# A change to a kernel

A Trainium2 kernel in Tile. Each change is traced through the code before it is run; then its result is given, and at the end why.

## The inputs

From the reference program:

~~~python
D_MODEL = 1024
BATCH = 1
SEQ = 256
DEPTH = 1
DEC_BATCH = 1
DEC_SEQ = 32
PAST_LEN = 256
CHUNK = 64
A_HEADS = 4
A_HEAD_DIM = 256
A_WIDTH = A_HEADS * A_HEAD_DIM
B_HEADS = 8
B_HEAD_DIM = 128
B_WIDTH = B_HEADS * B_HEAD_DIM
IDX_HEADS = 8
IDX_DIM = 64
TOPK_MAX = 256
Q_BLOCK = 16
N_BUCKETS = 32
MAX_DISTANCE = 128
LN_EPS = 1e-5
HEAD_NORM_EPS = 1e-6
DN_ALPHA = (2 * DEPTH) ** 0.25
DN_BETA = (8 * DEPTH) ** -0.25
COL_SIZES = (A_WIDTH, A_WIDTH, A_WIDTH, A_WIDTH, A_WIDTH, A_HEADS, A_HEADS,
             B_WIDTH, B_WIDTH, B_WIDTH, B_WIDTH, IDX_HEADS * IDX_DIM, IDX_DIM, IDX_HEADS,
             D_MODEL, D_MODEL)
IN_COLS = sum(COL_SIZES)
kernel_name = 'hybrid_mlstm_dsa_stream_step'
_drawn_inputs = setup_inputs
def setup_inputs(seed: int = 0) -> dict:
    key = jax.random.key(seed)
    ks = jax.random.split(key, 20)
    nrm = lambda i, shape: jax.random.normal(ks[i], shape, jnp.float32)
    return {
        'x_prompt': nrm(0, (BATCH, SEQ, D_MODEL)),
        'x_sample': nrm(1, (DEC_BATCH, DEC_SEQ, D_MODEL)),
        'cache_k': nrm(2, (DEC_BATCH, PAST_LEN, B_HEADS, B_HEAD_DIM)),
        'cache_v': nrm(3, (DEC_BATCH, PAST_LEN, B_HEADS, B_HEAD_DIM)),
        'cache_idx_k': nrm(4, (DEC_BATCH, PAST_LEN, IDX_DIM)),
        'state_C': nrm(5, (DEC_BATCH, A_HEADS, A_HEAD_DIM, A_HEAD_DIM)) * 0.1,
        'state_n': nrm(6, (DEC_BATCH, A_HEADS, A_HEAD_DIM)) * 0.5,
        'state_m': nrm(7, (DEC_BATCH, A_HEADS)),
        'w_in': nrm(8, (D_MODEL, IN_COLS)) * (D_MODEL ** -0.5),
        'b_gates': jnp.concatenate([0.1 * nrm(9, (A_HEADS,)),
                                    jnp.linspace(3.0, 6.0, A_HEADS, dtype=jnp.float32) + 0.01 * nrm(10, (A_HEADS,))]),
        'a_norm_g': 1.0 + 0.01 * nrm(11, (A_WIDTH,)),
        'w_out_a': nrm(12, (A_WIDTH, D_MODEL)) * (A_WIDTH ** -0.5) * DN_BETA,
        'w_out_b': nrm(13, (B_WIDTH, D_MODEL)) * (B_WIDTH ** -0.5) * DN_BETA,
        'w_o': nrm(14, (D_MODEL, D_MODEL)) * (D_MODEL ** -0.5) * DN_BETA,
        'rel_bias': 0.2 * nrm(15, (N_BUCKETS, B_HEADS)),
        'ln_g': 1.0 + 0.01 * nrm(16, (D_MODEL,)),
        'ln_b': 0.01 * nrm(17, (D_MODEL,)),
    }
def setup_inputs(seed=0):
    import zlib
    import numpy as np
    out = dict(_drawn_inputs(seed))
    spreads = {}
    factors = {'cache_k': 4.35,
     'cache_v': 3.473,
     'cache_idx_k': 3.929,
     'a_norm_g': 8.0,
     'w_out_b': 2.891,
     'rel_bias': 8.0,
     'ln_g': 5.714,
     'ln_b': 5.743}
    for name, (base, spread) in spreads.items():
        noise = np.random.default_rng([zlib.crc32(name.encode()), seed]).standard_normal(out[name].shape)
        drawn = base * np.exp(spread * noise) if base else spread * noise
        out[name] = __import__('jax').numpy.asarray(drawn.astype(out[name].dtype))
    for name, factor in factors.items():
        out[name] = (out[name] * factor).astype(out[name].dtype)
    return out
~~~

## The kernel

This version passes the check below. Parts that the changes do not touch are left out, as marked.

~~~python
from collections import defaultdict
from contextlib import ExitStack
import numpy as np
import concourse.bass as bass
import concourse.tile as tile
from concourse import mybir
from concourse._compat import with_exitstack
F32 = mybir.dt.float32
F32R = mybir.dt.float32r
BF = mybir.dt.bfloat16
AF = mybir.ActivationFunctionType
OP = mybir.AluOpType
# ... lines 13 to 15 left out
D = 1024
TP = 256
TS = 32
T = TP + TS
KT = D // 128
AH, AD = 4, 256
# ... lines 22 to 27 stand in the diff
HEAD_EPS = 1e-6
NREL = 576
REL0 = 287
MASK = -1e30
NOT_ADMISSIBLE = -3.0e38
TAKEN = -3.39e38
TAKEN_LIMIT = -3.2e38
SIZES = [("qa", 1024), ("ka", 1024), ("va", 1024), ("oa", 1024), ("za", 1024), ("ia", 4), ("fa", 4),
         ("qb", 1024), ("kb", 1024), ("vb", 1024), ("zb", 1024), ("qi", 512), ("ki", 64), ("wi", 8),
         ("ga", 1024), ("gb", 1024)]
START = {}
# ... lines 39 to 59 left out
ORDER = tile_order()
NT = len(ORDER)
POS = {t: i for i, t in enumerate(ORDER)}
def ap_of(t, offset, dims):
    return bass.AP(tensor=t.tensor, offset=t.offset + offset, ap=dims)
@with_exitstack
def body(ctx, tc, a, o):
    nc = tc.nc
    pe, act, dve, pool, sp = nc.tensor, nc.scalar, nc.vector, nc.gpsimd, nc.sync
    P = ctx.enter_context(tc.tile_pool(name="keep", bufs=1))
# ... lines 70 to 72 left out
    def sb(name, shape, dt=F32, tag=None, bufs=1):
        return P.tile(shape, dt, name=name, tag=tag or name, bufs=bufs)
    def bank(name, n=512):
        return ps.tile([128, 512], F32, name=name, tag="side", bufs=6)
    jobs = defaultdict(list)
    procs = []
    def at(slot, fn, *args):
        jobs[slot].append((fn, args))
    def start(slot, gen):
        at(slot, procs.append, gen)
    store, lazy = {}, {}
# ... lines 84 to 156 stand in the diff
        pe.matmul(pa[:8, :512], lhsT=relb, rhs=oneh[:, :512], start=True, stop=True)
        pb = bank("rb1")
# ... lines 159 to 180 stand in the diff
    gnat = sb("gnat", [128, 2, 3, 4])
# ... lines 182 to 196 stand in the diff
        store["ig"], store["z"] = ig, z
        act.activation(ig, p[64:68, :T], AF.Identity, bias=small[:, 0:1])
        act.activation(z, p[96:100, :T], AF.Identity, bias=small[:, 1:2])
        start(cur[0] + 1, gates())
        start(cur[0] + 1, index_weights())
        at(cur[0] + 3, lambda: sp.dma_start(o["idx_k"], kiT[0:64]))
    def index_weights():
        sm = store["sm"]
        p = bank("wn_p")
# ... lines 206 to 213 left out
        for i in range(4):
            dve.tensor_copy(ws[32 * i:32 * i + 32], wn[:TS, 2, 2 * i:2 * i + 2])
    def gates():
        ig, z = store["ig"], store["z"]
        t = [store["gt"][:, 2 + i] for i in range(4)]
        ones = store["gt"][:, 6]
        dve.memset(ones, 1.0)
        dve.scalar_tensor_tensor(t[0], z, -1.0, z, op0=OP.mult, op1=OP.max)
        yield
# ... lines 223 to 229 stand in the diff
        dve.tensor_scalar(t[2], t[1], 1.0 / 17.0, None, op0=OP.mult)
        for k in range(7, 0, -1):
            dve.scalar_tensor_tensor(t[2], t[2], 1.0 / (2 * k + 1), t[1], op0=OP.add, op1=OP.mult)
            if k % 3 == 0:
                yield
        dve.scalar_tensor_tensor(t[2], t[2], 1.0, t[0], op0=OP.add, op1=OP.mult)
# ... lines 236 to 238 left out
        dve.scalar_tensor_tensor(lf, t[2], -2.0, t[0], op0=OP.mult, op1=OP.add)
# ... lines 240 to 257 left out
        wst = sb("wsr", [4, T], tag="sg", bufs=3)
        act.activation(emn, m, AF.Exp, scale=-1.0)
# ... lines 260 to 268 left out
        for q, src in enumerate((g, emn, wst)):
# ... lines 270 to 273 left out
            pe.transpose(p[:TS, c:c + 4], src[:, TP:T], ident[:4, :4])
        dve.tensor_copy(gnat, p[:, 0:24].rearrange("p (a b c) -> p a b c", a=2, b=3))
        for h in range(AH):
            dve.tensor_copy(gns[32 * h:32 * h + 32], p[:TS, 24 + h:36:4])
        yield
        pb = bank("dec_p")
        pe.matmul(pb[:, 0:4], lhsT=ones[:, :128], rhs=dg, start=True, stop=True)
        for h in range(AH):
            pe.matmul(pb[:, 4 + 32 * h:36 + 32 * h], lhsT=sel[:, h], rhs=ums, start=True, stop=True)
# ... lines 283 to 304 stand in the diff
        srel = [sb(f"srel{i}", [128, T], tag="ba", bufs=2) for i in range(2)]
        for par in range(2):
            q = bank(f"ixs{par}")
# ... lines 308 to 357 stand in the diff
        for i in range(4):
            dve.tensor_scalar(mks[32 * i:32 * i + 32], accs, TAKEN_LIMIT, MASK, op0=OP.is_gt, op1=OP.mult)
        yield
        for h in range(0, 8, 2):
            dve.tensor_tensor(bm[:, h:h + 2], bm[:, h:h + 2], mk[:, None, :].to_broadcast([128, 2, 384]), OP.add)
# ... lines 363 to 368 stand in the diff
    cv = sb("cv", [128, 2, D], tag="cv")
    obT = qbT
# ... lines 371 to 378 stand in the diff
        for b in range(2):
            pe.transpose(p[:, 128 * b:128 * b + 128], vt[:, 128 * b:128 * b + 128], ident)
# ... lines 381 to 390 stand in the diff
            pe.matmul(q[32 * i:32 * i + 32, 0:256], lhsT=qbT[:, h, TP:T], rhs=lazy["ckT"][:, h], start=True, stop=True)
            pe.matmul(q[32 * i:32 * i + 32, 256:T], lhsT=qbT[:, h, TP:T], rhs=kbT[:, h, TP:T], start=True, stop=True)
        lg = sb(f"lgs{g}", [128, 384], tag="lg", bufs=3)[:, :T]
        st = sb(f"sts{g}", [128, 4], tag="st", bufs=3)
        dve.scalar_tensor_tensor(lg, q[:, :T], scale, bms[:, g], op0=OP.mult, op1=OP.add)
        dve.tensor_reduce(st[:, 0:1], lg, axis=AX.X, op=OP.max, negate=True)
        act.activation(lg, lg, AF.Exp, bias=st[:, 0:1], accum_out=st[:, 2:3])
        dve.reciprocal(st[:, 1:2], st[:, 2:3])
        dve.tensor_scalar(lg, lg, st[:, 1:2], None, op0=OP.mult)
        yield
        yield
        p = bank(f"aspt{g}")
        for b in range(2):
            pe.transpose(p[:, 128 * b:128 * b + 128], lg[:, 128 * b:128 * b + 128], ident)
# ... lines 405 to 421 stand in the diff
        for i, s in enumerate(parts):
            act.activation(lg[:, s], lg[:, s], AF.Exp, bias=st[:, i:i + 1], accum_out=st[:, 4 + i:5 + i])
        yield
        dve.reciprocal(st[:, 2:4], st[:, 4:6])
        for i, s in enumerate(parts):
# ... lines 427 to 435 stand in the diff
        q = bank(f"av{h}")
        pe.matmul(q[:, 0:256], lhsT=vn[:, 0, c], rhs=pt[:, 0:256], start=True, stop=False)
        pe.matmul(q[:, 128:256], lhsT=vn[:, 1, c], rhs=pt[:, 256:384], start=False, stop=True)
        i = 32 * (h % 4)
        pt = psT[h // 4]
        pe.matmul(q[:, 256:T], lhsT=cv[:, 0, c], rhs=pt[:, i:i + 32], start=True, stop=False)
        pe.matmul(q[:, 256:T], lhsT=cv[:, 1, c], rhs=pt[:, 128 + i:160 + i], start=False, stop=False)
        pe.matmul(q[:, 256:T], lhsT=vn[:TS, 2, c], rhs=pt[:TS, 256 + i:288 + i], start=False, stop=True)
# ... lines 444 to 454 stand in the diff
        for c, n, l, r in ((0, 256, slice(0, 128), slice(0, 256)), (256, 128, slice(128, 256), slice(128, 256))):
            for kd in range(2):
                pe.matmul(s[:, c:c + n], lhsT=kaT[:, 2 * h + kd, l], rhs=qaT[:, 2 * h + kd, r],
                          start=(kd == 0), stop=(kd == 1))
        sw = sb(f"sw{h}", [128, 384], tag="sw", bufs=2)
        dve.tensor_tensor(sw, s[:, 0:384], wmat[:, h], OP.mult)
        yield
        swh = sb(f"swh{h}", [128, 384], F32R, tag="lg", bufs=3)
# ... lines 463 to 493 stand in the diff
            first, last = sb_ == 0, sb_ == lb
            c = slice(c, c + 128)
            pe.matmul(num[lb][:, :258], lhsT=swh[:, c], rhs=v1h[:, sb_], start=first, stop=False)
            pe.matmul(num[lb][:, :258], lhsT=swh[:, c], rhs=v1l[:, sb_], start=False, stop=False)
# ... lines 498 to 515 stand in the diff
            c = slice(128 * vb, 128 * vb + 128)
            for b in range(2):
                pe.transpose(p[:, 128 * b:128 * b + 128], hn[:, b, c], ident)
            ba = sb(f"ba{h}{vb}", [128, TP], tag="ba", bufs=2)
            j = 2 * h + vb
# ... lines 521 to 526 stand in the diff
            lazy["bal"] = sb("bal", [128, 8, T], F32R, tag="a6")
        return lazy["bah"], lazy["bal"]
    def head_norm(h, num, emn, **kw):
        n = len(num)
        bs = sb(f"bs{h}", [128, n, 6], tag="bs", bufs=2)
        ag = sb(f"ag{h}", [128, n, 2], tag="ag", bufs=2)
        dd = sb(f"dd{h}", [128, n, 2], tag="dd", bufs=2)
        hn = sb(f"hn{h}", [128, n, 256], **kw)
# ... lines 535 to 544 left out
        for b in range(n):
            dve.tensor_scalar(hn[:, b], num[b][:, 0:256], ag[:, b, 0:1], dd[:, b, 1:2],
                              op0=OP.subtract, op1=OP.mult)
        return hn
    def mlstm_sample():
        stC = lazy["stC"]
        q3 = qaT[:, :, TP:T]
        s = bank("ss")
        for h in range(AH):
# ... lines 554 to 562 stand in the diff
        for h in range(AH):
            r = slice(32 * h, 32 * h + 32)
            dve.tensor_tensor(sw[r, r], s[r, 0:TS], wms[r], OP.mult)
        qs = sb("qs", [128, 8, TS])
        for h in range(AH):
            dve.tensor_tensor(qs[:, 2 * h:2 * h + 2], q3[:, 2 * h:2 * h + 2],
                              qscale[:, h:h + 1, :].to_broadcast([128, 2, TS]), OP.mult)
# ... lines 570 to 585 stand in the diff
            for h in range(AH):
                pe.matmul(num[32 * h:32 * h + 32, :257], lhsT=qs[:, 2 * h + kd], rhs=stC[:, h, kd],
# ... lines 588 to 606 stand in the diff
        bah, bal = branch_a()
        p = bank("hts")
        for vb in range(2):
            pe.transpose(p[:, 128 * vb:128 * vb + 128], hn[:, 0, 128 * vb:128 * vb + 128], ident)
        ba = sb("bas", [128, 2, 4, TS], tag="ba", bufs=2)
        for vb in range(2):
            dve.tensor_tensor(ba[:, vb], p[:, 128 * vb:128 * vb + 128].rearrange("p (h t) -> p h t", h=4),
                              GT[:, vb:8:2, TP:T], OP.mult)
            act.copy(bah[:, vb:8:2, TP:T], ba[:, vb])
            dve.tensor_tensor(bal[:, vb:8:2, TP:T], ba[:, vb], bah[:, vb:8:2, TP:T].bitcast(F32), OP.subtract)
    mhalf = sb("mhalf", [128, 3])
    at(20, lambda: dve.memset(mhalf, -0.5))
    tmp_sig = {}
    def evac(t, p):
        n, j = ORDER[t]
        q = p[:, :T]
# ... lines 623 to 631 stand in the diff
                at(t + 3, lambda: sp.dma_start(o["k"], kbT))
# ... lines 633 to 648 stand in the diff
                lazy["bbl"] = sb("bbl", [128, 8, T], F32R, tag="a2")
            sg = sb(f"sg{t}", [128, T], tag="sg", bufs=3)
            act.activation(sg, q, AF.Sigmoid)
            dve.tensor_tensor(sg, q, sg, OP.mult)
            dve.tensor_tensor(sg, sg, obT[:, j], OP.mult)
            act.copy(lazy["bbh"][:, j], sg)
            dve.tensor_tensor(lazy["bbl"][:, j], sg, lazy["bbh"][:, j].bitcast(F32), OP.subtract)
        elif n == "oa":
# ... lines 657 to 672 left out
        elif n == "wa":
# ... lines 674 to 676 left out
            sg = tmp_sig["ga", j]
            dve.tensor_tensor(sg, q, sg, OP.mult)
            dve.tensor_tensor(sg, sg, lazy["mB"][:, j], OP.add)
            act.copy(lazy["mxh"][:, j], sg)
            dve.tensor_tensor(lazy["mxl"][:, j], sg, lazy["mxh"][:, j].bitcast(F32), OP.subtract)
        elif n == "wo":
# ... lines 683 to 689 stand in the diff
        if n == "wb":
            return lazy["bbh"], lazy["bbl"]
        if n == "wa":
            return lazy["bah"], lazy["bal"]
# ... lines 694 to 705 stand in the diff
            pe.matmul(p[:, :T], lhsT=wl[:, c], rhs=h[:, k], start=False, stop=(k == KT - 1))
# ... lines 707 to 723 stand in the diff
        for b in range(2):
# ... lines 725 to 751 stand in the diff
    for h in range(BH):
# ... lines 753 to 793 stand in the diff
    rel = np.arange(NREL) - REL0
    n = np.abs(rel)
    bucket = np.where(n < 8, n, 8 + sum((n >= c).astype(np.int64) for c in (12, 16, 23, 32, 46, 64, 91)))
    bucket = bucket + np.where(rel > 0, 16, 0)
    onehot = np.zeros((32, NREL), np.float32)
    onehot[bucket, np.arange(NREL)] = 1.0
    return cst, sel, onehot
def pack_weights(w_in, w_out_a, w_out_b, w_o):
    w = np.zeros((128, NT, KT, 128), np.float32)
    for t, (n, j) in enumerate(ORDER):
# ... lines 804 to 809 left out
        if n in START:
            src, c = w_in, START[n] + 128 * j
        else:
            src, c = {"wa": w_out_a, "wb": w_out_b, "wo": w_o}[n], 128 * j
        w[:, t] = src[:, c:c + 128].reshape(KT, 128, 128).transpose(1, 0, 2)
    return w.reshape(128, NT, KT * 128)
def kernel(x_prompt, x_sample, cache_k, cache_v, cache_idx_k, state_C, state_n, state_m,
# ... lines 817 to 822 left out
    cst, sel, onehot = constants()
# ... lines 824 to 859 left out
    cs = r["C_sample"].transpose(1, 2, 0, 3).reshape(4, 256, 257)
# ... lines 861 to 864 left out
~~~

## The check

Each version is built for the chip and then run in the instruction-level simulator with its race detector on. The run must end, and the outputs must be finite and agree with the reference within bounds. A version can fail by a data race, a semaphore race, a deadlock, NaN or inf, wrong values, a read of memory that it has not written, or a refusal by the build. The simulator fills memory that was never written with NaN and refuses most reads of bytes that still belong to an earlier tile. Tile gives a tile its slot at its first write; tiles of one tag take their slots in the order in which the code first writes them, while other ready work may be reordered; a deadlock over slots is found when the kernel is built.

## Change 1, to the kernel above

~~~diff
--- before.py
+++ after.py
@@ -22,6 +22,8 @@
 BH, BD = 8, 128
 IH, ID = 8, 64
 CHUNK = 64
+WARM = 12
+MID = 3
 PAST = 256
 ALPHA = 2.0 ** 0.25
 LN_EPS = 1e-5
@@ -84,73 +86,81 @@
     stage = {}
     split = {}
     loaded = set()
+    def parts(t):
+        n = 2 if t < 2 else 1
+        f = KT * 128 // n
+        return [slice(c * f, (c + 1) * f) for c in range(n)]
     def load_tile(t):
         if t >= NT or t in loaded:
             return
         loaded.add(t)
-        w = sb(f"wst{t}", [128, KT * 128], tag="wst", bufs=5)
-        n = 2 if t == 0 else 1
-        f = KT * 128 // n
-        for c in range(n):
-            sp.dma_start(w[:, c * f:(c + 1) * f], a["w"][:, t, c * f:(c + 1) * f])
-        stage[t] = w
+        stage[t] = sb(f"wst{t}", [128, KT * 128], tag="wst", bufs=4)
+        for s in parts(t):
+            load_part(t, s)
+    def load_part(t, s):
+        sp.dma_start(stage[t][:, s], a["w"][:, t, s])
     def split_tile(t):
         if t >= NT:
             return
         load_tile(t)
-        w = stage.pop(t)
-        wh = sb(f"wh{t}", [128, KT * 128], F32R, tag="wh", bufs=3)
-        wl = sb(f"wl{t}", [128, KT * 128], F32R, tag="wl", bufs=3)
-        n = 2 if t == 0 else 1
-        f = KT * 128 // n
-        for c in range(n):
-            s = slice(c * f, (c + 1) * f)
-            act.copy(wh[:, s], w[:, s])
-            dve.tensor_tensor(wl[:, s], w[:, s], wh[:, s].bitcast(F32), OP.subtract)
-        split[t] = (wh, wl)
+        for s in parts(t):
+            split_part(t, s)
+    def split_part(t, s):
+        if t not in split:
+            split[t] = (sb(f"wh{t}", [128, KT * 128], F32R, tag="wh", bufs=4),
+                        sb(f"wl{t}", [128, KT * 128], F32R, tag="wl", bufs=4))
+        w, (wh, wl) = stage[t], split[t]
+        act.copy(wh[:, s], w[:, s])
+        dve.tensor_tensor(wl[:, s], w[:, s], wh[:, s].bitcast(F32), OP.subtract)
     xst = sb("xst", [128, KT, T], tag="a4")
     xh = sb("xh", [128, KT, T], F32R)
     xl = sb("xl", [128, KT, T], F32R)
+    warm = sb("warm", [128, 256], BF)
+    pool.memset(warm, 0.0)
+    wp = bank("warm_p")
+    for _ in range(WARM):
+        pe.matmul(wp[:, :256], lhsT=warm[:, :128], rhs=warm, start=True, stop=True)
+    early = sb("early", [128, 2064], tag="v1l")
+    sel = early[:4, 0:512].rearrange("p (h c) -> p h c", h=4)
+    bms = early[:, 512:1088].rearrange("p (g t) -> p g t", g=2)
+    kiT = early[:, 1088:1376]
+    cki = early[:, 1376:1632]
+    early2 = sb("early2", [128, 2 * NREL], tag="vaT")
+    oneh = early2[:32, 0:NREL]
+    rtab = early2[:8, NREL:]
+    stage[0] = sb("wst0", [128, KT * 128], tag="wst", bufs=4)
+    loaded.add(0)
     for c in range(4):
         s = slice(2 * c, 2 * c + 2)
         sp.dma_start(xst[:, s], a["x"][:, s])
-        if c == 0:
-            load_tile(0)
+        if c < 2:
+            load_part(0, parts(0)[c])
     load_tile(1)
-    load_tile(2)
-    cst = sb("cst", [128, 320])
+    relb = sb("relb", [32, 8])
+    sp.dma_start(relb, a["rel_bias"])
+    sp.dma_start(oneh, a["onehot"])
+    cst = sb("cst", [128, 192])
     sp.dma_start(cst, a["cst"])
-    ident = cst[:, 0:128]
-    stack = cst[:, 288:320]
-    sel = sb("sel", [4, 4, 128])
-    sp.dma_start(sel, a["sel"])
+    ident, smask, stack = cst[:, 0:128], cst[:, 128:160], cst[:, 160:192]
     small = sb("small", [4, 3])
     sp.dma_start(small, a["small"])
-    relb = sb("relb", [32, 8])
-    sp.dma_start(relb, a["rel_bias"])
-    oneh = sb("oneh", [32, NREL], tag="v1", bufs=2)
-    sp.dma_start(oneh, a["onehot"])
+    load_tile(2)
+    sp.dma_start(sel, a["sel"])
+    for c in range(2):
+        sp.dma_start(cki[64 * c:64 * c + 64], a["cache_idx_k"])
     load_tile(3)
     ang = sb("ang", [128, 8])
     sp.dma_start(ang, a["a_norm_g"])
-    cki = sb("cki", [128, PAST], tag="oc", bufs=3)
-    for c in range(2):
-        sp.dma_start(cki[64 * c:64 * c + 64], a["cache_idx_k"])
     for c in range(4):
         s = slice(2 * c, 2 * c + 2)
         act.copy(xh[:, s], xst[:, s])
+        if c < 2:
+            f = parts(0)[c]
+            split_part(0, f)
         dve.tensor_tensor(xl[:, s], xst[:, s], xh[:, s].bitcast(F32), OP.subtract)
-        if c == 0:
-            split_tile(0)
     split_tile(1)
-    identb = sb("identb", [128, 128], BF)
-    maskb = sb("maskb", [128, 128], BF)
-    def consts():
-        dve.tensor_copy(identb, ident)
-        dve.tensor_copy(maskb, cst[:, 128:256])
-    at(1, consts)
     def bias_table():
-        r = sb("rtab", [8, NREL], tag="v1", bufs=2)
+        r = rtab
         scr = dr.tile([8, 128, 384], F32, name="rscr")
         scs = dr.tile([8, TS, 320], F32, name="rscs")
         pa = bank("rb0")
@@ -159,22 +169,21 @@
         pe.matmul(pb[:8, :64], lhsT=relb, rhs=oneh[:, 512:], start=True, stop=True)
         act.copy(r[:, :512], pa[:8, :512])
         act.copy(r[:, 512:], pb[:8, :64])
-        yield
+        while cur[0] < 8:
+            yield
         sp.dma_start(scr, r[:, None, REL0 - 255:REL0 + 129].to_broadcast([8, 128, 384]))
         sp.dma_start(scs, r[:, None, 0:320].to_broadcast([8, TS, 320]))
         yield
         yield
         bm = sb("bm", [128, 8, 384], tag="a5")
-        bms = sb("bms", [128, 2, T])
-        store["bm"], store["bms"] = bm, bms
-        sp.dma_start(bm[:, :, 128:384], ap_of(scr, 127, [[383, 128], [128 * 384, 8], [1, 256]]))
+        store["bm"] = bm
+        sp.dma_start(bm[:, :, 0:256], ap_of(scr, 127, [[383, 128], [128 * 384, 8], [1, 256]]))
         for i in range(4):
             sp.dma_start(bms[32 * i:32 * i + 32],
                          ap_of(scs, i * TS * 320 + 31, [[319, TS], [4 * TS * 320, 2], [1, T]]))
         yield
-        pool.tensor_copy(bm[:, :, 0:128], bm[:, :, 256:384])
-    start(2, bias_table())
-    kiT = sb("kiT", [128, T])
+        pool.tensor_copy(bm[:, :, 256:384], bm[:, :, 128:256])
+    start(1, bias_table())
     wn = sb("wn", [128, 3, 8])
     ws = sb("ws", [128, 2])
     u = sb("u", [4, T])
@@ -182,15 +191,25 @@
     gns = sb("gns", [128, 3])
     wms = sb("wms", [128, TS])
     ums = sb("ums", [4, TS])
+    us = sb("us", [64, TP], F32R, tag="kw", bufs=2)
+    sels = sb("sels", [64, 4, 128], F32R, tag="kw", bufs=2)
+    def selectors():
+        pool.memset(us.bitcast(F32), 0.0)
+        pool.memset(sels.bitcast(F32), 0.0)
+        for c in (0, 32):
+            act.copy(sels[c:c + 4], sel)
+    at(6, selectors)
     decb = sb("decb", [128, 4])
     qscale = sb("qscale", [128, 4, TS])
     wmat = sb("wmat", [128, 4, 384])
     def evac_small(p):
-        sm = sb("sm", [128, T], tag="kw", bufs=2)
+        sm = early[:, 1632:1920]
         store["sm"] = sm
         act.copy(sm, p[:, :T])
         act.copy(kiT[0:64], p[0:64, :T])
         act.copy(kiT[64:128], p[0:64, :T])
+        act.copy(kih, kiT[:, :TP])
+        dve.tensor_tensor(kil, kiT[:, :TP], kih.bitcast(F32), OP.subtract)
         gt = sb("gt", [4, 7, T], tag="stC")
         ig, z = gt[:, 0], gt[:, 1]
         store["gt"] = gt
@@ -223,7 +242,9 @@
         act.activation(t[1], t[0], AF.Exp, scale=-1.0)
         yield
         dve.tensor_scalar(t[0], t[1], 2.0, None, op0=OP.add)
+        yield
         dve.reciprocal(t[0], t[0])
+        yield
         dve.tensor_mul(t[0], t[0], t[1])
         yield
         dve.tensor_mul(t[1], t[0], t[0])
@@ -283,22 +304,33 @@
         dve.tensor_copy(decb, pb[:, 0:4])
         act.activation(qscale, pb[:, 4:132].rearrange("p (h t) -> p h t", h=4), AF.Exp)
         yield
+        act.copy(us[0:4], u[:, :TP])
+        dve.tensor_tensor(us[32:36], u[:, :TP], us[0:4].bitcast(F32), OP.subtract)
         w = bank("wsp")
         for h in range(AH):
             pe.matmul(w[32 * h:32 * h + 32, 0:TS], lhsT=sel[:, h, 0:TS], rhs=u[:, TP:T], start=True, stop=True)
-        dve.tensor_tensor(wms, w[:, 0:TS], cst[:, 256:288], OP.add)
+        dve.tensor_tensor(wms, w[:, 0:TS], smask, OP.add)
         yield
         act.activation(wms, wms, AF.Exp, bias=gns[:, 0:1])
         for h in range(AH):
             w = bank(f"w{h}")
-            pe.matmul(w[:, 0:256], lhsT=sel[:, h], rhs=u[:, 0:256], start=True, stop=False)
-            pe.matmul(w[:, 0:128], lhsT=identb, rhs=maskb, start=False, stop=True)
-            pe.matmul(w[:, 256:384], lhsT=sel[:, h], rhs=u[:, 128:256], start=True, stop=False)
-            pe.matmul(w[:, 256:384], lhsT=identb, rhs=maskb, start=False, stop=True)
+            pe.matmul(w[:, 0:256], lhsT=sels[:, h], rhs=us, start=True, stop=True)
             act.activation(wmat[:, h, 0:256], w[:, 0:256], AF.Exp, bias=gnat[:, 0, 0, h:h + 1])
-            act.activation(wmat[:, h, 256:384], w[:, 256:384], AF.Exp, bias=gnat[:, 1, 0, h:h + 1])
-            yield
-    qiT = [sb(f"qiT{i}", [128, 2, T], tag="hn", bufs=2) for i in range(2)]
+            act.activation(wmat[:, h, 256:384], w[:, 128:256], AF.Exp, bias=gnat[:, 1, 0, h:h + 1])
+            for c in (0, 256):
+                pool.affine_select(wmat[:, h, c:c + 128], wmat[:, h, c:c + 128], pattern=[[1, 128]], base=0,
+                                   channel_multiplier=-1, compare_op=OP.is_ge, fill=0.0)
+            yield
+    qst = sb("qst", [128, IH, TP], F32R, tag="cv")
+    qis = sb("qis", [128, 4, TS])
+    kih = sb("kih", [128, TP], F32R, tag="hn", bufs=2)
+    kil = sb("kil", [128, TP], F32R, tag="hn", bufs=2)
+    def evac_qi(j, p):
+        act.copy(qis[:, j], p[:, TP:T])
+        for e in range(2):
+            own, other, h = slice(64 * e, 64 * e + 64), slice(64 - 64 * e, 128 - 64 * e), 2 * j + e
+            act.copy(qst[own, h], p[own, :TP])
+            dve.tensor_tensor(qst[other, h], p[own, :TP], qst[own, h].bitcast(F32), OP.subtract)
     def index():
         acc = sb("acc", [128, 384], tag="sw", bufs=2)
         accs = sb("accs", [TS, T], tag="sw", bufs=2)
@@ -308,50 +340,49 @@
             base = 64 * par
             for i in range(4):
                 h = 2 * i + par
-                lhs = qiT[i // 2][base:base + 64, i % 2, TP:T]
+                lhs = qis[base:base + 64, i]
                 pe.matmul(q[32 * i:32 * i + 32, 0:256], lhsT=lhs, rhs=cki[base:base + 64], start=True, stop=True)
                 pe.matmul(q[32 * i:32 * i + 32, 256:T], lhsT=lhs, rhs=kiT[base:base + 64, TP:T], start=True, stop=True)
             dve.tensor_scalar(srel[par], q[:, :T], 0.0, ws[:, par:par + 1], op0=OP.max, op1=OP.mult)
             yield
+        dve.tensor_tensor(srel[0], srel[0], srel[1], OP.add)
         for j in range(IH // 2):
             p = [bank(f"ix{j}{e}") for e in range(2)]
-            for q, k, n in ((slice(0, 128), 0, 128), (slice(128, 256), 128, 256)):
-                for e in range(2):
-                    base = 64 * e
-                    pe.matmul(p[e][:, k:k + n], lhsT=qiT[j // 2][base:base + 64, j % 2, q],
-                              rhs=kiT[base:base + 64, 0:n], start=True, stop=True)
+            for e in range(2):
+                h, own = 2 * j + e, slice(64 * e, 64 * e + 64)
+                for c, q in ((0, slice(128, 256)), (256, slice(0, 128))):
+                    pe.matmul(p[e][:, c:c + 256], lhsT=qst[:, h, q], rhs=kih, start=True, stop=False)
+                    pe.matmul(p[e][:, c:c + 256], lhsT=qst[own, h, q], rhs=kil[own], start=False, stop=True)
             for e in range(2):
                 h = 2 * j + e
                 r = sb(f"r{h}", [128, 384], tag="lg", bufs=3)
                 act.activation(r, p[e][:, :384], AF.Relu)
                 w0, w1 = wn[:, 0, h:h + 1], wn[:, 1, h:h + 1]
-                if h == 0:
-                    dve.tensor_scalar(acc[:, 0:128], r[:, 0:128], w0, None, op0=OP.mult)
-                    dve.tensor_scalar(acc[:, 128:384], r[:, 128:384], w1, None, op0=OP.mult)
-                else:
-                    dve.scalar_tensor_tensor(acc[:, 0:128], r[:, 0:128], w0, acc[:, 0:128],
-                                             op0=OP.mult, op1=OP.add)
-                    dve.scalar_tensor_tensor(acc[:, 128:384], r[:, 128:384], w1, acc[:, 128:384],
-                                             op0=OP.mult, op1=OP.add)
+                for c, w in ((slice(0, 256), w1), (slice(256, 384), w0)):
+                    if h == 0:
+                        dve.tensor_scalar(acc[:, c], r[:, c], w, None, op0=OP.mult)
+                    else:
+                        dve.scalar_tensor_tensor(acc[:, c], r[:, c], w, acc[:, c], op0=OP.mult, op1=OP.add)
             yield
             if j == 0:
                 p = bank("ixsum")
-                for par in range(2):
-                    pe.matmul(p[:TS, :T], lhsT=stack, rhs=srel[par], start=(par == 0), stop=(par == 1))
+                pe.matmul(p[:TS, :T], lhsT=stack, rhs=srel[0], start=True, stop=True)
                 act.copy(accs, p[:TS, :T])
             yield
-        dve.memset(acc[0:64, 64:128], NOT_ADMISSIBLE)
-        dve.memset(acc[0:64, 128 + 192:384], NOT_ADMISSIBLE)
+        dve.memset(acc[0:64, 256 + 64:384], NOT_ADMISSIBLE)
+        dve.memset(acc[0:64, 192:256], NOT_ADMISSIBLE)
         top = sb("top", [128, 3, 8])
         for r in range(9):
-            for i, (w, rows) in enumerate(((acc[:, 0:128], 128), (acc[:, 128:384], 128), (accs, TS))):
+            if r % 2:
+                yield
+            for i, (w, rows) in enumerate(((acc[:, 256:384], 128), (acc[:, 0:256], 128), (accs, TS))):
                 if r == 8 and i < 2:
                     continue
                 tt = top[:rows, i]
                 dve.max(tt, w)
                 dve.match_replace(w, tt, w, TAKEN)
             yield
-        bm, bms = store["bm"], store["bms"]
+        bm = store["bm"]
         mk = sb("mk", [128, 384], tag="lg", bufs=3)
         mks = srel[0]
         dve.tensor_scalar(mk, acc, TAKEN_LIMIT, MASK, op0=OP.is_gt, op1=OP.mult)
@@ -363,6 +394,7 @@
             if h % 4 == 0:
                 yield
         dve.tensor_tensor(bms, bms, mks[:, None, :].to_broadcast([128, 2, T]), OP.add)
+        store["masked"] = True
     qbT = sb("qbT", [128, 8, T], tag="a1")
     kbT = sb("kbT", [128, 8, T], tag="a2")
     vn = sb("vn", [128, 3, D], tag="a6")
@@ -371,8 +403,8 @@
     def load_cache_k():
         lazy["ckT"] = sb("ckT", [128, 8, PAST], tag="a4")
         sp.dma_start(lazy["ckT"], a["cache_k"])
-    at(3, load_cache_k)
-    at(5, lambda: sp.dma_start(cv, a["cache_v"]))
+    at(18, load_cache_k)
+    at(22, lambda: sp.dma_start(cv, a["cache_v"]))
     scale = float(np.float32(BD ** -0.5))
     def vb_natural(h, vt):
         p = bank(f"vbn{h}")
@@ -381,10 +413,11 @@
         pe.transpose(p[:TS, 256:384], vt[:, TP:T], ident)
         c = slice(128 * h, 128 * h + 128)
         act.copy(vn[:, 0:2, c], p[:, 0:256].rearrange("p (b c) -> p b c", b=2))
-        dve.tensor_copy(vn[:TS, 2, c], p[:TS, 256:384])
+        act.copy(vn[:TS, 2, c], p[:TS, 256:384])
     psT = {}
     def attn_sample(g):
-        bms = store["bms"]
+        while "masked" not in store:
+            yield
         q = bank(f"as{g}")
         for i in range(4):
             h = 4 * g + i
@@ -405,17 +438,19 @@
         pe.transpose(p[:TS, 256:384], lg[:, 256:T], ident)
         pt = sb(f"pst{g}", [128, 384], tag="kw", bufs=2)
         act.copy(pt[:, 0:256], p[:, 0:256])
-        dve.tensor_copy(pt[:TS, 256:384], p[:TS, 256:384])
+        act.copy(pt[:TS, 256:384], p[:TS, 256:384])
         psT[g] = pt
     def attn(h):
+        while "masked" not in store or h // 4 not in psT:
+            yield
         bm = store["bm"]
         q = bank(f"al{h}")
-        pe.matmul(q[:, 0:128], lhsT=qbT[:, h, 0:128], rhs=kbT[:, h, 0:128], start=True, stop=True)
-        pe.matmul(q[:, 128:384], lhsT=qbT[:, h, 128:256], rhs=kbT[:, h, 0:256], start=True, stop=True)
+        pe.matmul(q[:, 256:384], lhsT=qbT[:, h, 0:128], rhs=kbT[:, h, 0:128], start=True, stop=True)
+        pe.matmul(q[:, 0:256], lhsT=qbT[:, h, 128:256], rhs=kbT[:, h, 0:256], start=True, stop=True)
         lg = sb(f"lg{h}", [128, 384], tag="lg", bufs=3)
         st = sb(f"st{h}", [128, 8], tag="st", bufs=3)
         dve.scalar_tensor_tensor(lg, q[:, :384], scale, bm[:, h], op0=OP.mult, op1=OP.add)
-        parts = (slice(0, 128), slice(128, 384))
+        parts = (slice(0, 256), slice(256, 384))
         for i, s in enumerate(parts):
             dve.tensor_reduce(st[:, i:i + 1], lg[:, s], axis=AX.X, op=OP.max, negate=True)
         yield
@@ -427,9 +462,9 @@
             dve.tensor_scalar(lg[:, s], lg[:, s], st[:, 2 + i:3 + i], None, op0=OP.mult)
         yield
         p = bank(f"apt{h}")
-        for i in range(3):
-            pe.transpose(p[:, 128 * i:128 * i + 128], lg[:, 128 * i:128 * i + 128], ident)
-        pt = sb(f"pt{h}", [128, 384], tag="v1", bufs=2)
+        for i, c in enumerate((256, 0, 128)):
+            pe.transpose(p[:, 128 * i:128 * i + 128], lg[:, c:c + 128], ident)
+        pt = sb(f"pt{h}", [128, 384], tag="sw", bufs=2)
         act.copy(pt, p[:, :384])
         yield
         c = slice(128 * h, 128 * h + 128)
@@ -444,11 +479,16 @@
         act.copy(obT[:, h], q[:, :T])
     qaT = sb("qaT", [128, 8, T], tag="a3")
     kaT = sb("kaT", [128, 8, T])
-    vaT = sb("vaT", [128, 8, T])
-    def load_state():
+    def load_states():
         lazy["stC"] = sb("stC", [128, 4, 2, 257])
         sp.dma_start(lazy["stC"], a["state_C"])
-    at(30, load_state)
+    def load_state():
+        lazy["v1h"] = sb("v1h", [128, AH, 2, 258], F32R, tag="cv")
+        lazy["v1l"] = sb("v1l", [128, AH, 2, 258], F32R, tag="v1l")
+        pool.memset(lazy["v1h"][:, :, :, 256:258].bitcast(F32), 1.0)
+        pool.memset(lazy["v1l"][:, :, :, 256:258].bitcast(F32), 0.0)
+    at(POS["zb", 7], load_state)
+    at(POS["qa", 6], load_states)
     def mlstm(h):
         GT = lazy["GT"]
         s = bank(f"s{h}")
@@ -463,31 +503,16 @@
         swl = sb(f"swl{h}", [128, 384], F32R, tag="lg", bufs=3)
         act.copy(swh, sw)
         dve.tensor_tensor(swl, sw, swh.bitcast(F32), OP.subtract)
-        v1h = sb(f"v1h{h}", [128, 2, 258], F32R, tag="v1", bufs=2)
-        v1l = sb(f"v1l{h}", [128, 2, 258], F32R, tag="v1", bufs=2)
-        pool.memset(v1h.bitcast(F32)[:, :, 256:258], 1.0)
-        pool.memset(v1l.bitcast(F32)[:, :, 256:258], 0.0)
+        v1h, v1l = lazy["v1h"][:, h], lazy["v1l"][:, h]
         p = bank(f"vt{h}")
         for kd in range(2):
             for b in range(2):
                 pe.transpose(p[:, 256 * b + 128 * kd:256 * b + 128 * kd + 128],
-                             vaT[:, 2 * h + kd, 128 * b:128 * b + 128], ident)
+                             lazy["vaT"][:, 2 * h + kd, 128 * b:128 * b + 128], ident)
         pv = p.rearrange("p (b c) -> p b c", b=2)
         act.copy(v1h[:, :, 0:256], pv)
         dve.tensor_tensor(v1l[:, :, 0:256], pv, v1h[:, :, 0:256].bitcast(F32), OP.subtract)
         yield
-        kwh = sb(f"kwh{h}", [128, 2, 256], F32R, tag="kw", bufs=2)
-        kwl = sb(f"kwl{h}", [128, 2, 256], F32R, tag="kw", bufs=2)
-        p = bank(f"kt{h}")
-        for kd in range(2):
-            for b in range(2):
-                pe.transpose(p[:, 256 * b + 128 * kd:256 * b + 128 * kd + 128],
-                             kaT[:, 2 * h + kd, 128 * b:128 * b + 128], ident)
-        for b in range(2):
-            k = slice(256 * b, 256 * b + 256)
-            act.activation(kwh[:, b], p[:, k], AF.Identity, scale=gnat[:, b, 2, h:h + 1])
-            dve.scalar_tensor_tensor(kwl[:, b], p[:, k], gnat[:, b, 2, h:h + 1], kwh[:, b].bitcast(F32),
-                                     op0=OP.mult, op1=OP.subtract)
         yield
         num = [bank(f"n{h}{b}") for b in range(2)]
         for lb, c, sb_ in ((0, 0, 0), (1, 128, 0), (1, 256, 1)):
@@ -498,18 +523,8 @@
             pe.matmul(num[lb][:, :258], lhsT=swl[:, c], rhs=v1h[:, sb_], start=False, stop=last)
         hn = head_norm(h, num, gnat[:, :, 1, h], tag="hn", bufs=2)
         yield
-        for kd in range(2):
-            p = bank(f"c{h}{kd}")
-            k = slice(128 * kd, 128 * kd + 128)
-            for b in range(2):
-                pe.matmul(p[:, :258], lhsT=kwh[:, b, k], rhs=v1h[:, b], start=(b == 0), stop=False)
-                pe.matmul(p[:, :258], lhsT=kwh[:, b, k], rhs=v1l[:, b], start=False, stop=False)
-                pe.matmul(p[:, :258], lhsT=kwl[:, b, k], rhs=v1h[:, b], start=False, stop=(b == 1))
-            oc = sb(f"oc{h}{kd}", [128, 257], tag="oc", bufs=3)
-            act.copy(oc, p[:, :257])
-            at(cur[0] + 2, lambda kd=kd, oc=oc: sp.dma_start(o["C_prompt"][:, h, kd], oc))
-        yield
-        yield
+        while "state_done" not in store or cur[0] <= POS["za", 2 * h + 1] + 1:
+            yield
         bah, bal = branch_a()
         for vb in range(2):
             p = bank(f"ht{h}{vb}")
@@ -521,6 +536,34 @@
             dve.tensor_tensor(ba, p[:, :TP], GT[:, j, :TP], OP.mult)
             act.copy(bah[:, j, :TP], ba)
             dve.tensor_tensor(bal[:, j, :TP], ba, bah[:, j, :TP].bitcast(F32), OP.subtract)
+    def k_weighted(h):
+        if h == 0:
+            lazy["kwh"] = sb("kwh", [128, AH, 2, 256], F32R, tag="a1")
+            lazy["kwl"] = sb("kwl", [128, AH, 2, 256], F32R, tag="a3")
+        kwh, kwl = lazy["kwh"][:, h], lazy["kwl"][:, h]
+        p = bank(f"kt{h}")
+        for kd in range(2):
+            for b in range(2):
+                pe.transpose(p[:, 256 * b + 128 * kd:256 * b + 128 * kd + 128],
+                             kaT[:, 2 * h + kd, 128 * b:128 * b + 128], ident)
+        for b in range(2):
+            k = slice(256 * b, 256 * b + 256)
+            act.activation(kwh[:, b], p[:, k], AF.Identity, scale=gnat[:, b, 2, h:h + 1])
+            dve.scalar_tensor_tensor(kwl[:, b], p[:, k], gnat[:, b, 2, h:h + 1], kwh[:, b].bitcast(F32),
+                                     op0=OP.mult, op1=OP.subtract)
+    def state_prompt(h):
+        kwh, kwl, v1h, v1l = (lazy[n][:, h] for n in ("kwh", "kwl", "v1h", "v1l"))
+        if h == 0:
+            lazy["oc"] = sb("oc_all", [128, AH, 2, 257], tag="a6")
+        oc = lazy["oc"][:, h]
+        for kd in range(2):
+            p = bank(f"c{h}{kd}")
+            k = slice(128 * kd, 128 * kd + 128)
+            for b in range(2):
+                pe.matmul(p[:, :258], lhsT=kwh[:, b, k], rhs=v1h[:, b], start=(b == 0), stop=False)
+                pe.matmul(p[:, :258], lhsT=kwh[:, b, k], rhs=v1l[:, b], start=False, stop=False)
+                pe.matmul(p[:, :258], lhsT=kwl[:, b, k], rhs=v1h[:, b], start=False, stop=(b == 1))
+            act.copy(oc[:, kd], p[:, :257])
     def branch_a():
         if "bah" not in lazy:
             lazy["bah"] = sb("bah", [128, 8, T], F32R, tag="a1")
@@ -554,9 +597,9 @@
             for kd in range(2):
                 pe.matmul(s[32 * h:32 * h + 32, 0:TS], lhsT=kaT[:, 2 * h + kd, TP:T], rhs=q3[:, 2 * h + kd],
                           start=(kd == 0), stop=(kd == 1))
-        tails = [sb(f"tail{i}", [128, 2, 4, TS], tag=f"tail{i}") for i in range(2)]
+        tails = [sb(f"tail{i}", [128, 2, 4, TS], tag="ba", bufs=2) for i in range(2)]
         for kd in range(2):
-            pool.tensor_copy(tails[0][:, kd], vaT[:, kd:8:2, TP:T])
+            pool.tensor_copy(tails[0][:, kd], lazy["vaT"][:, kd:8:2, TP:T])
             pool.tensor_copy(tails[1][:, kd], kaT[:, kd:8:2, TP:T])
         sw = sb("sws", [128, 128], tag="sw", bufs=2)
         dve.memset(sw, 0.0)
@@ -570,16 +613,29 @@
         yield
         p = bank("vks")
         v1 = sb("v1s", [128, 258])
-        kw = sb("kws", [128, 256])
         dve.memset(v1[:, 256:258], 1.0)
         for kd in range(2):
             for i, src in enumerate(tails):
                 c = 256 * i + 128 * kd
                 pe.transpose(p[:, c:c + 128], src[:, kd].rearrange("p h t -> p (h t)"), ident)
         act.copy(v1[:, 0:256], p[:, 0:256])
-        dve.tensor_scalar(kw, p[:, 256:512], gns[:, 2:3], None, op0=OP.mult)
-        yield
-        yield
+        kw = sb("kws", [128, 258], tag="sw", bufs=2)
+        dve.tensor_scalar(kw[:, 0:256], p[:, 256:512], gns[:, 2:3], None, op0=OP.mult)
+        yield
+        stk = sb("stk", [96, 2, AH, 258], F32R, tag="a6")
+        cst_k, cst_v = stk[:, 0, :, 0:256], stk[:, 1]
+        hi = [sb(f"hi{i}", [128, 258], F32R, tag="kw", bufs=2) for i in range(2)]
+        for i, (src, n) in enumerate(((kw, 256), (v1, 258))):
+            act.copy(hi[i][:, :n], src[:, :n])
+            for h in range(AH):
+                r = slice(32 * h, 32 * h + 32)
+                dst = stk[:, i, h, :n]
+                lo, hh = ((64, (0, 32)), (32, (0, 64)))[i]
+                dve.tensor_tensor(dst[lo:lo + 32], src[r, :n], hi[i][r, :n].bitcast(F32), OP.subtract)
+                for c in hh:
+                    act.copy(dst[c:c + 32], src[r, :n])
+                if h % 2:
+                    yield
         num = bank("ns")
         pe.matmul(num[:, :257], lhsT=sw, rhs=v1[:, :257], start=True, stop=False)
         for kd in range(2):
@@ -588,19 +644,16 @@
                           start=False, stop=(kd == 1))
         hn = head_norm("s", [num], gns[:, 1:2])
         yield
-        for kd in range(2):
-            k = slice(128 * kd, 128 * kd + 128)
-            ps_ = [bank(f"cs{h}{kd}") for h in range(AH)]
-            for h in range(AH):
-                r = slice(32 * h, 32 * h + 32)
-                pe.matmul(ps_[h][:, :257], lhsT=kw[r, k], rhs=v1[r, :257], start=True, stop=True)
-            for h in range(AH):
-                oc = sb(f"ocs{h}{kd}", [128, 257], tag="oc", bufs=3)
-                dve.scalar_tensor_tensor(oc, stC[:, h, kd], decb[:, h:h + 1], ps_[h][:, :257],
+        for h in range(AH):
+            k, v = cst_k[:, h], cst_v[:, h]
+            for kd in range(2):
+                p = bank(f"cs{h}{kd}")
+                pe.matmul(p[:, :258], lhsT=k[:, 128 * kd:128 * kd + 128], rhs=v, start=True, stop=True)
+                dve.scalar_tensor_tensor(stC[:, h, kd], stC[:, h, kd], decb[:, h:h + 1], p[:, :257],
                                          op0=OP.mult, op1=OP.add)
-                at(cur[0] + 2, lambda h=h, kd=kd, oc=oc: sp.dma_start(o["C_sample"][:, h, kd], oc))
-            yield
-            yield
+            yield
+        store["state_done"] = True
+        at(cur[0] + 2, lambda: sp.dma_start(o["C_sample"], stC))
         while cur[0] <= POS["za", 7] + 1:
             yield
         GT = lazy["GT"]
@@ -623,9 +676,9 @@
         if n == "sm":
             evac_small(p)
         elif n == "qi":
-            dve.tensor_copy(qiT[j // 2][:, j % 2], q)
+            evac_qi(j, p)
         elif n == "qb":
-            dve.tensor_copy(qbT[:, j], q)
+            act.copy(qbT[:, j], q)
         elif n == "kb":
             act.copy(kbT[:, j], q)
             if j == BH - 1:
@@ -633,16 +686,18 @@
         elif n == "vb":
             vt = sb(f"vt_{j}", [128, T], tag="sg", bufs=3)
             act.copy(vt, q)
-            at(t + 2, vb_natural, j, vt)
+            at(t + 1, vb_natural, j, vt)
             if j == BH - 1:
                 at(t + 5, lambda: sp.dma_start(o["v"][0:TP].rearrange("(b p) c -> p b c", p=128), vn[:, 0:2]))
                 at(t + 5, lambda: sp.dma_start(o["v"][TP:T], vn[:TS, 2]))
         elif n == "qa":
-            dve.tensor_copy(qaT[:, j], q)
+            act.copy(qaT[:, j], q)
         elif n == "ka":
             act.mul(kaT[:, j], q, AD ** -0.5)
         elif n == "va":
-            dve.tensor_copy(vaT[:, j], q)
+            if j == 0:
+                lazy["vaT"] = sb("vaT", [128, 8, T], tag="vaT")
+            act.copy(lazy["vaT"][:, j], q)
         elif n == "zb":
             if j == 0:
                 lazy["bbh"] = sb("bbh", [128, 8, T], F32R, tag="a4")
@@ -683,7 +738,7 @@
             yt = sb(f"yt{j}", [128, T], tag="sg", bufs=3)
             act.copy(yt, q)
             if j < 7:
-                at(t + 2, y_natural, j, yt)
+                at(t + 1, y_natural, j, yt)
             else:
                 y_natural(j, yt)
     def moving(n):
@@ -694,12 +749,14 @@
         if n == "wo":
             return lazy["mxh"], lazy["mxl"]
         return xh, xl
-    def product(t):
+    def product(t, side):
         n, j = ORDER[t]
         h, l = moving(n)
         wh, wl = split.pop(t)
         p = ps.tile([128, 512], F32, name=f"pj{t}", tag="proj", bufs=2)
         for k in range(KT):
+            if k == MID:
+                side()
             c = slice(128 * k, 128 * k + 128)
             pe.matmul(p[:, :T], lhsT=wh[:, c], rhs=h[:, k], start=(k == 0), stop=False)
             pe.matmul(p[:, :T], lhsT=wh[:, c], rhs=l[:, k], start=False, stop=False)
@@ -707,17 +764,21 @@
         return p
     def load_tail():
         lazy["xn"] = sb("xn", [128, 2, D], tag="vaT")
-        lazy["z"] = sb("z_", [128, 2, D], tag="cv")
         xz = sb("xz", [TS, 2, D], tag="stC")
         lazy["xs"], lazy["zs"] = xz[:, 0], xz[:, 1]
-        gb = sb("lngb", [128, 2, D], tag="kaT")
-        lazy["g"], lazy["b"] = gb[:, 0], gb[:, 1]
         lazy["bst"] = sb("bst", [128, 3, 8, 6], tag="sg", bufs=3)
+        lazy["mv"] = sb("mv", [128, 3, 2])
+        pool.memset(lazy["mv"], 1.0)
         sp.dma_start(lazy["xn"], a["x_nat"][0:TP].rearrange("(b p) c -> p b c", p=128))
         sp.dma_start(lazy["xs"], a["x_nat"][TP:T])
+    def load_affine():
+        lazy["z"] = sb("z_", [128, 2, D], tag="xl")
+        gb = sb("lngb", [128, 2, D], tag="xh")
+        lazy["g"], lazy["b"] = gb[:, 0], gb[:, 1]
         sp.dma_start(lazy["g"], ap_of(a["ln_g"], 0, [[0, 128], [1, D]]))
         sp.dma_start(lazy["b"], ap_of(a["ln_b"], 0, [[0, 128], [1, D]]))
-    at(95, load_tail)
+    at(POS["ga", 3], load_tail)
+    at(POS["wo", 0], load_affine)
     def y_natural(j, yt):
         p = bank(f"y{j}")
         c = slice(128 * j, 128 * j + 128)
@@ -725,27 +786,43 @@
             pe.transpose(p[:, 128 * b:128 * b + 128], yt[:, 128 * b:128 * b + 128], ident)
         pe.transpose(p[:TS, 256:384], yt[:, TP:T], ident)
         z, zs = lazy["z"], lazy["zs"]
+        dve.scalar_tensor_tensor(zs[:, c], lazy["xs"][:, c], ALPHA, p[:TS, 256:384], op0=OP.mult, op1=OP.add)
         dve.scalar_tensor_tensor(z[:, :, c], lazy["xn"][:, :, c], ALPHA,
                                  p[:, 0:256].rearrange("p (b c) -> p b c", b=2), op0=OP.mult, op1=OP.add)
-        dve.scalar_tensor_tensor(zs[:, c], lazy["xs"][:, c], ALPHA, p[:TS, 256:384], op0=OP.mult, op1=OP.add)
         bst = lazy["bst"]
+        dve.bn_stats(bst[:TS, 2, j], zs[:, c])
         for b in range(2):
             dve.bn_stats(bst[:, b, j], z[:, b, c])
-        dve.bn_stats(bst[:TS, 2, j], zs[:, c])
     def finish():
-        z, zs, bst = lazy["z"], lazy["zs"], lazy["bst"]
-        mv = sb("mv", [128, 3, 2])
+        z, zs, bst, mv = lazy["z"], lazy["zs"], lazy["bst"], lazy["mv"]
+        g, be = lazy["g"], lazy["b"]
         rs = sb("rs", [128, 3])
-        for b in range(3):
+        nb = sb("nb", [TS, 1])
+        for b in (2, 0, 1):
             r = 128 if b < 2 else TS
-            zz = z[:, b] if b < 2 else zs
             dve.bn_aggr(mv[:r, b], bst[:r, b].rearrange("p a b -> p (a b)"))
-            dve.tensor_scalar(mv[:r, b, 1:2], mv[:r, b, 1:2], LN_EPS, None, op0=OP.add)
-            pool.tensor_tensor(rs[:r, b:b + 1], mv[:r, b, 1:2], mhalf[:r, 0:1], OP.pow)
-            dve.scalar_tensor_tensor(zz, zz, mv[:r, b, 0:1], lazy["g"][:r], op0=OP.subtract, op1=OP.mult)
-            dve.scalar_tensor_tensor(zz, zz, rs[:r, b:b + 1], lazy["b"][:r], op0=OP.mult, op1=OP.add)
-            sp.dma_start(o["y"][128 * b:128 * b + r], zz)
-    start(POS["qi", 3] + 3, index())
+        dve.tensor_scalar(mv[:, :, 1], mv[:, :, 1], LN_EPS, None, op0=OP.add)
+        pool.tensor_tensor(rs, mv[:, :, 1], mhalf, OP.pow)
+        dve.scalar_tensor_tensor(z[:, 0], z[:, 0], mv[:, 0, 0:1], g, op0=OP.subtract, op1=OP.mult)
+        dve.scalar_tensor_tensor(nb, mv[:TS, 2, 0:1], -1.0, rs[:TS, 2:3], op0=OP.mult, op1=OP.mult)
+        for h in range(2):
+            state_prompt(h)
+        sp.dma_start(o["C_prompt"][:, 0:2], lazy["oc"][:, 0:2])
+        act.activation(zs, zs, AF.Identity, bias=nb, scale=rs[:TS, 2:3])
+        pool.tensor_mul(zs[:, :512], zs[:, :512], g[:TS, :512])
+        pool.tensor_add(zs[:, :512], zs[:, :512], be[:TS, :512])
+        dve.scalar_tensor_tensor(z[:, 0], z[:, 0], rs[:, 0:1], be, op0=OP.mult, op1=OP.add)
+        dve.scalar_tensor_tensor(z[:, 1], z[:, 1], mv[:, 1, 0:1], g, op0=OP.subtract, op1=OP.mult)
+        dve.scalar_tensor_tensor(z[:, 1], z[:, 1], rs[:, 1:2], be, op0=OP.mult, op1=OP.add)
+        dve.tensor_mul(zs[:, 512:], zs[:, 512:], g[:TS, 512:])
+        dve.tensor_add(zs[:, 512:], zs[:, 512:], be[:TS, 512:])
+        for h in range(2, AH):
+            state_prompt(h)
+        sp.dma_start(o["y"][0:128], z[:, 0])
+        sp.dma_start(o["C_prompt"][:, 2:4], lazy["oc"][:, 2:4])
+        sp.dma_start(o["y"][128:256], z[:, 1])
+        sp.dma_start(o["y"][TP:T], zs)
+    start(POS["qi", 3] + 2, index())
     s0 = POS["vb", 7] + 4
     start(s0 - 2, attn_sample(0))
     start(s0 + 9, attn_sample(1))
@@ -753,41 +830,40 @@
         start(s0 + 2 + (5 * h) // 2, attn(h))
     for h in range(AH):
         start(POS["za", 2 * h + 1] - 2, mlstm(h))
-    start(POS["oa", 0], mlstm_sample())
+    start(POS["zb", 4], mlstm_sample())
+    for h in range(AH):
+        at(POS["wo", 1] + h, k_weighted, h)
     cur = [0]
-    prev = None
-    for t in range(NT):
-        cur[0] = t
-        load_tile(t + 4)
-        if prev is not None:
-            evac(t - 1, prev)
-        for fn, args in jobs.pop(t, []):
+    def side():
+        for fn, args in jobs.pop(cur[0], []):
             fn(*args)
         for g in list(procs):
             if next(g, StopIteration) is StopIteration:
                 procs.remove(g)
-        prev = product(t)
-        split_tile(t + 2)
+    prev = None
+    for t in range(NT):
+        cur[0] = t
+        for i in range(4, t + 7):
+            load_tile(i)
+        if prev is not None:
+            evac(t - 1, prev)
+        if t > 0:
+            split_tile(t + 3)
+        prev = product(t, side)
+        if t == 0:
+            split_tile(2)
+            split_tile(3)
     cur[0] = NT
-    t = NT
-    while jobs or procs:
-        cur[0] = t
-        for fn, args in jobs.pop(t, []):
-            fn(*args)
-        for g in list(procs):
-            if next(g, StopIteration) is StopIteration:
-                procs.remove(g)
-        t += 1
+    assert not procs and not jobs, (procs, jobs)
     evac(NT - 1, prev)
     finish()
 def constants():
-    cst = np.zeros((128, 320), np.float32)
+    cst = np.zeros((128, 192), np.float32)
     i = np.arange(128)
     cst[i, i] = 1.0
     s, l = np.meshgrid(i, i, indexing="ij")
-    cst[:, 128:256] = np.where(s > l, MASK, 0.0)
-    cst[:, 256:288] = np.tile(np.where(s > l, MASK, 0.0)[:TS, :TS], (4, 1))
-    cst[i, 288 + i % 32] = 1.0
+    cst[:, 128:160] = np.tile(np.where(s > l, MASK, 0.0)[:TS, :TS], (4, 1))
+    cst[i, 160 + i % 32] = 1.0
     sel = np.zeros((4, 4, 128), np.float32)
     for h in range(4):
         sel[h, h] = 1.0
~~~

### Trace

1. Hunks, in order.
 - Weights: `parts`, `load_part`, `split_part`; tag `wst` 5→4 slots, `wh` and `wl` 3→4.
 - Preamble: `warm` matmuls; `early` (tag `v1l`) holds sel, bms, kiT, cki and sm; `early2` (tag `vaT`) holds oneh and rtab; `cst` is 192 wide.
 - Bias table: the halves of `bm` swap.
 - Gates: `us`/`sels` (tag `kw`), F32R products, `affine_select` for the mask.
 - Index: `qst` (tag `cv`), `kih`/`kil` (tag `hn`), `qis`; the halves of `acc` swap.
 - Attention: waits on `masked` and `psT`, swapped halves, `pt` in tag `sw`.
 - mLSTM: shared `v1h` (`cv`) and `v1l`; `kwh` (`a1`), `kwl` (`a3`), `oc_all` (`a6`); sample state through `stk` (`a6`), in place in stC.
 - Tail: z in tag `xl`, affine in tag `xh`, a new `finish`, `side()` inside `product`, no drain loop.

2. Weight slots. At t=0 the loop loads tiles 4, 5 and 6. wst4 and wst5 take the slots of 0 and 1, split in the preamble; wst6 needs tile 2, split after `product(0)`. That split depends on neither DMA 6 nor its slot, so no cycle. At t=50, tile 56 needs the slot of 52, split at t=49. wh53, split at t=50, needs wh49, read by `product(49)`. At the end `t >= NT` returns. Does tile 0 load both parts? `load_part(0, parts(0)[c])` for c=0,1 covers 0:512 and 512:1024; both are split before `product(0)`. Closed. `parts` inside `attn` is a local name only.

3. Sub-tiles of `early`: sel 0:512, bms 512:1088 (2·288), kiT 1088:1376, cki 1376:1632, sm 1632:1920, inside 2064. `early2`: 576+576=1152. No overlap. Each range has its writer: DMA for sel, cki, oneh and bms; ACT for sm, kiT and rtab. `warm` is memset before the matmuls read it.

4. Order. `tile_order` is left out. Is the schedule consistent? The old `at(30, load_state)` and the count 1+4+24 suggest sm 0, qi 1–4, q/k/v 5–28, then qa, ka, va to 52 and zb 53–60. This is inferred, so the timings below are conditional on it.

5. Index values. `evac_qi` writes hi to its own half and lo to the other; DVE's SBUF input and its PSUM input both start at 64e, and the output at the other half is partition aligned. kih holds the same rows in both halves, so the K=128 product is (hi+lo)·kih; the K=64 one adds hi·kil on the same base. Only lo·lo is dropped. In the bank the group at 0:256 is complete before the start at 256 clears written-bits, and the Trainium skill's PSUM page says a start clears bits, not data. ReLU reads :384, all written. Columns 0:256 are queries 128–255 with w1, 256:384 are queries 0–127 with w0. The memsets at `256 + 64:384` and `192:256` match.

6. `bm`: the DMA now fills 0:256, and 256:384 copies 128:256, the diagonal block as before. In `attn` the transposes take columns (256, 0, 128), so pt 0:256 holds key block 0 for both query blocks and 256:384 key block 1. That agrees with the unchanged value matmuls.

7. Waits. `index` yields 2+8+13+1+2=26 times, so starting at 6 it sets `masked` at 32. attn_sample(0), started at 30, spins until then and comes after index in `procs`. attn_sample(1) starts at 41 and sets psT[1] at about 43, before attn(4) at 44. attn(7), from 51, writes obT at about 55; zb7 is evacuated at 61 and zb0 at 54, long after attn(0). No stale obT read.

8. Gates. Are `us` rows 4–31 and 36–63 written? `selectors` at 6 memsets both tiles; with the two added yields, gates starts at 2 and reaches `act.copy(us[0:4]...)` after slot 7. sels repeats sel at 0 and 32, so the product is u hi + u lo. The −1e30 mask is gone before Exp: can it overflow for s>l? The exponent gains the sum of −log f over at most 127 steps; with forget biases 3 to 6 and unit-variance projections that is about ten or so, far below 88. `affine_select` then keeps l−s ≥ 0 and fills 0 rather than multiplying. Closed, on magnitude.

9. Sample state. K stack: rows 0 and 32 hi, row 64 lo. V stack: rows 0 and 64 hi, row 32 lo. The K=96 product gives hi·hi + hi·lo + lo·hi. All 96 rows are written for every h; columns 256:258 come from v1, memset to 1. Both SBUF inputs of each subtract start at 32h, so the quadrant hazard of the Trainium skill's VectorE page does not arise. stC is updated in place after the `num` matmuls that read it, and its DMA follows; xz takes that slot only on release.

10. Reuse by tag. stk in `a6` needs vn free: the last read is attn(7) at 55, and mlstm_sample starts at 57. v1h (`cv`) and v1l at zb7=60 follow the cv and bms reads. sws and kws take two `sw` slots after pt7; kws is released by the stk copies, sws by `num`. hi0 and hi1 need pst0 and pst1, read by attn. oc_all is first written in `finish`, after wa has read bal. kwh at wo1 follows all wa reads of bah, since wo needs every mx tile. kwl in `a3`: another holder could be in left-out lines; if its last read comes before `k_weighted` at wo1, the wait enters no cycle.

11. `side()` at k=3. Could a product read `bah` before side writes it? mlstm and the sample tail finish at about za7+2; the old code finished at about za7+5 and wa had to come later. y_natural: evac of wo j runs at t+1 before side, and `at(t + 1)` lands in that same slot; load_affine at wo0 precedes it. wo6 uses slot NT−1, so the final assert meets no leftover job from it. mlstm_sample needs about 13 slots from 57, so `state_done` comes near 70, well before the tail.

12. Tail. z and lngb are 2048 words in slots of 2304, after xh and xl's last projection. `mv` is memset to 1.0 whole, so the [128,3] pow meets no unwritten rows. zs = rs·zs − mean·rs, then g and b. Pool touches SBUF only, never PSUM.

13. Space. Growth: v1l 8256, wh/wl 8192, about 1.1 KiB more. Removed: wst 4096, v1 4608, oc 3168, bms 2304, sel 2048, tails 2048, kiT 1152, kws 1024, and smaller ones. The net is a reduction.

14. Weighing. No place yields a certain failure. The riskiest access is `stk` and v1h taking the slots of vn and cv, closed by the `psT`/`masked` ordering and zb's need of obT; the residue is the hidden order, hidden tags and the host packing of `cst`. The forecast is that the version passes.

Verdict before the run: it passes the check (chance of passing: 80 in 100).

### Result

The version passed the check.

## Why change 1 passed

A near version deadlocked:

~~~text
DeadlockException: Deadlock detected!
Tile srel1_426 (needed by I-482, InstTensorScalarPtr from kernel.py::346) is waiting for a slot of tag 'ba' of pool 'keep' (bufs=2); all of that tag's slots are held by srel0_425, us_138.
Tile wst15_561 (needed by I-562, InstDMACopy from kernel.py::101) is waiting for a slot of tag 'wst' of pool 'keep' (bufs=4); all of that tag's slots are held by wst11_364, wst12_401, wst13_452, wst14_498.
If the tiles on a line above must be live at the same time, raise bufs= for their tag or give some of them another tag.
  line 927, in kernel: with tile.TileContext(nc) as tc:
~~~

From that version to this one:

~~~diff
--- before.py
+++ after.py
@@ -192,5 +192,5 @@
     wms = sb("wms", [128, TS])
     ums = sb("ums", [4, TS])
-    us = sb("us", [64, TP], F32R, tag="ba", bufs=2)
+    us = sb("us", [64, TP], F32R, tag="kw", bufs=2)
     sels = sb("sels", [64, 4, 128], F32R, tag="kw", bufs=2)
     def selectors():
~~~

The change leaves `us` and `sels` alone on the two `kw` slots: `sm` moves into `early`, and the `kwh{h}`/`kwl{h}` tiles of `kw` are gone. The next `kw` writer is `pst0`. It comes after `"masked"`, which the end of `index()` sets, and after two more yields. By then `gates()` has likely issued its last read of `us`, `pe.matmul(w[:, 0:256], lhsT=sels[:, h], rhs=us, ...)`; some of its lines are left out.

The near version puts `us` in tag `ba`, whose two slots `srel0` and `srel1` both need. `selectors()` writes `us` first. `index()` then takes the other slot for `srel0`, and I-482, a write of `srel1`, waits with `srel0_425, us_138` holding the tag. `srel0` stays live because `mks = srel[0]` is read at the end of `index()`. `us` is freed only after the `w{h}` matmuls. Likely these need VectorE work, such as `dve.tensor_tensor(us[32:36], ...)`, queued behind I-482, which closes the cycle. The stalled `wst15_561` is likely a consequence.

The deciding rule comes from the message and the stated slot rule: a write that waits for a slot must not hold up the last accesses of all the tiles that hold its tag's slots; at least one of those tiles must be able to finish. `tag="kw"` satisfies it.

On a chip. No chip run of this version is shown, and a pass in the simulator leaves that open.

The trace in hindsight. The forecast was right, but no step checked the `us`/`sels` slots against their next tenant. Step 8 checks only what is written in them; step 10 covers `kw` only for `hi0`/`hi1` after `pst`. The pass settles that omission.

Two of step 11's approximate counts are slightly high, without harm to its conclusion. "needs about 13 slots from 57" with "near 70": the printed yields are 1+1+4+1+4 = 11, so `state_done` is set at 68, given start 57. "the old code finished at about za7+5": old `mlstm(3)` has six yields from za7−2, so za7+4.

Steps 4, 7, 10 and 11 rest on the left-out `tile_order`. Step 8's slot 7 does not need the left-out `gates()` lines: the nine printed yields before `act.copy(us[0:4], ...)` already put that copy at slot 11 or later, given start 2. The result settles doubts over order, hidden tags and `cst` packing for this check.

To carry over. When a scratch tile is put on a shared tag, list that tag's other tiles in order of first write and check that the write that would need its slot cannot hold up the tile's last access, especially when reader and next writer sit in interleaved generators.
